# A change to a kernel

A Trainium2 kernel in raw Bass. Each change is traced through the code before it is run; then its result is given, and at the end why.

## The inputs

From the reference program:

~~~python
D_MODEL = 1024
BATCH = 1
SEQ = 256
DEPTH = 1
GRID_W = 64
CTX_LEN = 256
RMS_EPS = 1e-6
N_MOD = 6
NA_HEADS = 8
NA_HEAD_DIM = 64
NA_WIDTH = NA_HEADS * NA_HEAD_DIM
WIN_ROWS = 8
WIN_COLS = 16
NA_QCB = 16
NA_KCB = 32
HG_HEADS = 4
HG_DK = 128
HG_DV = 128
HG_KEY_WIDTH = HG_HEADS * HG_DK
HG_WIDTH = HG_HEADS * HG_DV
HG_CHUNK = 64
GQA_Q_HEADS = 8
GQA_KV_HEADS = 2
GQA_HEAD_DIM = 64
GQA_Q_WIDTH = GQA_Q_HEADS * GQA_HEAD_DIM
GQA_KV_WIDTH = GQA_KV_HEADS * GQA_HEAD_DIM
GQA_BLOCK = 128
ROPE_THETA = 10000.0
N_BRANCHES = 3
BRANCH_W = 512
N_GROUPS = 4
EXPERTS_PER_GROUP = 4
N_EXPERTS = N_GROUPS * EXPERTS_PER_GROUP
TOP_K = 2
EXPERT_HIDDEN = 512
IN_SPLITS = (NA_WIDTH, NA_WIDTH, NA_WIDTH,
             HG_KEY_WIDTH, HG_KEY_WIDTH, HG_KEY_WIDTH, HG_WIDTH, HG_WIDTH,
             GQA_Q_WIDTH, GQA_KV_WIDTH, GQA_KV_WIDTH,
             D_MODEL, D_MODEL, D_MODEL)
kernel_name = 'hybrid_na_hgrn2_gqa_hmoe_dit'
_drawn_inputs = setup_inputs
def setup_inputs(seed: int = 0) -> dict:
    key = jax.random.key(seed)
    ks = iter(jax.random.split(key, 32))
    d = D_MODEL
    def nrm(shape, s):
        return jax.random.normal(next(ks), shape, jnp.float32) * s
    return {
        'x': nrm((BATCH, SEQ, d), 1.0),
        'c': nrm((BATCH, d), 1.0),
        'ctx': nrm((BATCH, CTX_LEN, d), 1.0),
        'c_ctx': nrm((d,), 1.0),
        'w_ada': nrm((DEPTH, d, N_MOD * d), 0.5 * d ** -0.5),
        'b_ada': nrm((DEPTH, N_MOD * d), 0.02),
        'g_mix': 1.0 + nrm((DEPTH, d), 0.1),
        'g_ffn': 1.0 + nrm((DEPTH, d), 0.1),
        'w_in': nrm((DEPTH, d, IN_COLS), d ** -0.5),
        'na_rpb': nrm((DEPTH, NA_HEADS, 2 * WIN_ROWS - 1, 2 * WIN_COLS - 1), 0.1),
        'hg_lb_logits': nrm((DEPTH, 2, HG_KEY_WIDTH), 1.0),
        'hg_norm_g': 1.0 + nrm((DEPTH, HG_DV), 0.1),
        'gqa_qnorm_g': 1.0 + nrm((DEPTH, GQA_HEAD_DIM), 0.1),
        'gqa_knorm_g': 1.0 + nrm((DEPTH, GQA_HEAD_DIM), 0.1),
        'w_branch': nrm((DEPTH, N_BRANCHES, BRANCH_W, d), BRANCH_W ** -0.5),
        'w_out': nrm((DEPTH, d, d), d ** -0.5),
        'w_group_router': nrm((DEPTH, d, N_GROUPS), d ** -0.5),
        'b_group_router': nrm((DEPTH, N_GROUPS), 0.01),
        'w_expert_router': nrm((DEPTH, d, N_EXPERTS), d ** -0.5),
        'b_expert_router': nrm((DEPTH, N_EXPERTS), 0.01),
        'w_exp_gate': nrm((DEPTH, N_EXPERTS, d, EXPERT_HIDDEN), d ** -0.5),
        'w_exp_up': nrm((DEPTH, N_EXPERTS, d, EXPERT_HIDDEN), d ** -0.5),
        'w_exp_down': nrm((DEPTH, N_EXPERTS, EXPERT_HIDDEN, d), EXPERT_HIDDEN ** -0.5),
        'g_final': 1.0 + nrm((d,), 0.1),
    }
def setup_inputs(seed=0):
    import zlib
    import numpy as np
    out = dict(_drawn_inputs(seed))
    spreads = {}
    factors = {'b_ada': 3.642,
     'g_mix': 2.972,
     'na_rpb': 8.0,
     'hg_norm_g': 4.031,
     'gqa_qnorm_g': 8.0,
     'gqa_knorm_g': 8.0,
     'b_group_router': 53.874,
     'b_expert_router': 64.0,
     'g_ffn': 4.481}
    for name, (base, spread) in spreads.items():
        noise = np.random.default_rng([zlib.crc32(name.encode()), seed]).standard_normal(out[name].shape)
        drawn = base * np.exp(spread * noise) if base else spread * noise
        out[name] = jnp.asarray(drawn.astype(out[name].dtype))
    for name, factor in factors.items():
        out[name] = (out[name] * factor).astype(out[name].dtype)
    return out
~~~

## The kernel

This version passes the check below. Parts that the changes do not touch are left out, as marked.

~~~python
import numpy as np
import concourse.bass as bass
from concourse import mybir
from concourse.alu_op_type import AluOpType as ALU
from contextlib import ExitStack
F32 = mybir.dt.float32
I32 = mybir.dt.int32
I8 = mybir.dt.int8
U32 = mybir.dt.uint32
ACT = mybir.ActivationFunctionType
AX = mybir.AxisListType
P = 128
D = 1024
KD = D // P
L = 256
NT = L // P
GRID = 64
ROWS = L // GRID
WR, WC = 8, 16
HD = 64
NH = 8
HGH = 4
NE = 16
NG = 4
EPG = NE // NG
EH = 512
KH = EH // P
BW = NH * HD
CAP = 64
PAIRS = NE // 2
MAXPASS = L // CAP
EPS = 1e-6
QSCALE = HD ** -0.5
NEG = -1e30
# ... lines 35 to 41 stand in the diff
SLOTS = 10
SLOT = 4096
RING_SLOTS = (3, 4, 5, 6, 7, 0, 9, 8, 1, 2)
LAP = 2 * len(RING_SLOTS) + 3
PASS_SLOTS = ((3, 4), (0, 8), (1, 2))
LAST = PAIRS - 1
STORED = LAST * P
LOADS = 12 * PAIRS
SLOT_OF = [n % FSLOTS for n in range(len(FRONT))]
USES = [len([n for n in range(1, len(FRONT)) if SLOT_OF[n] == s]) for s in range(FSLOTS)]
MIXES = 4
MIX_K = KD // MIXES
def earlier(n):
    return [m for m in range(n) if SLOT_OF[m] == SLOT_OF[n]]
SEVEN = ("hi", "nk", "nv")
PRODUCTS = 6
def product_no(name, last):
    return PRODUCTS * SEVEN.index(name) + last
def sums_no(name, last):
    return 7 * SEVEN.index(name) + last
def operand_no(name, last):
    return 1 + 4 * SEVEN.index(name) + last
def group_fills(name):
    if name in SEVEN:
        return [(name, 0, "sums")]
    if name in ("ff", "fb"):
        n = 4
    elif name[:2] in ("br",):
        n = 4
    else:
        n = 2
    return [(name, i, "dve" if name[:2] in ("br", "ou") else "act") for i in range(n)]
FILLS = [f for g in FRONT if g[:3] != "out" for f in group_fills(g)]
# ... lines 75 to 87 stand in the diff
def multiplied(name):
    return max(n for n, f in enumerate(FILLS) if f[0] == name) + 1
def emptied(n):
    who = FILLS[n][2]
    return who, (7 if who == "sums" else 1) * sum(f[2] == who for f in FILLS[:n + 1])
UNITS = [(k, t, c) for k in ("na", "gq") for t in range(NT) for c in range(4)]
STEPS = len(UNITS)
FILLER = [n for n in range(fill_no("gq"), fill_no("br0"))]
FILLER_AT = {i: [] for i in range(STEPS)}
for _i, _n in enumerate(FILLER):
    FILLER_AT[_i * STEPS // len(FILLER)].append(_n)
G_STEP = [i for i in range(STEPS) if fill_no("gkv", 1) in FILLER_AT[i]][0]
GATE_FILLS = fill_no("gate5", 1)
LEVELS = 8
GQA_TURN = 2 * 4 - 1
SHARED = [("mix", g) for g in range(MIXES)] + [("kc", i) for i in range(4)]
SHARED += [(f"lev{v}", i) for v in range(LEVELS) for i in range(NT)] + [("s0", i) for i in range(2)]
SHARED += [("lev8", i) for i in range(2)] + [("o", i) for i in range(2)] + [("osq", i) for i in range(2)]
def ada_in_step(i):
    return [POOLED[i]] if 0 <= i < LOOP_SUMS else []
for _i in range(STEPS):
    SHARED += [("ada", g) for g in ada_in_step(_i)]
    if _i == GQA_TURN:
        SHARED += [("gqT", 0), ("gqT", 1), ("gkT", 0)]
    SHARED += [("pT", 2 * _i), ("pT", 2 * _i + 1)]
def shared_no(name, i=0):
    return SHARED.index((name, i))
def build(nc, d):
    ctx = ExitStack()
    with ctx:
        TOTAL = 56470
        sb = ctx.enter_context(nc.sbuf_tensor("sb", [P, TOTAL], F32))
        banks = [ctx.enter_context(nc.psum_tensor(f"bank{i}", [P, 512], F32)) for i in range(8)]
# ... lines 121 to 147 left out
        gkv = at(A0 + 11264, 4, 256)
# ... lines 149 to 156 left out
        w_sums = {"hi": [at(A0 + 1024 * i, 4, L) for i in range(2)]}
        w_sums["nk"] = w_sums["nv"] = [at(F0 + 2048 + 1024 * i, 4, L) for i in range(2)]
# ... lines 159 to 188 left out
        gq = at(C0 + 10240, NT, 512)
# ... lines 190 to 225 left out
        sums = keep(32)
# ... lines 227 to 248 left out
        ada_sum = {g: at(F0 + 4096 + 512 * i, 512) for i, g in enumerate(ROW_GROUPS)}
# ... lines 250 to 262 left out
        masks = ctx.enter_context(nc.sbuf_tensor("masks", [P, LEVELS - 1, P], I8))
# ... lines 264 to 278 left out
        out_by = {"act": sem("fill_out_act"), "dve": sem("fill_out_dve"), "sums": sem("fill_out_sums")}
# ... lines 280 to 326 left out
        def wait_emptied(eng, n):
            who, count_ = emptied(n)
            eng.wait_ge(out_by[who], count_)
        def w_part(name, fh, kh):
            w = slot[SLOT_OF[FRONT.index(name)]].rearrange("p (k f) -> p k f", f=512)
# ... lines 332 to 334 left out
        def out_part(name, fh, th):
            if name == "nk":
                return na_k[:, 2 * fh:2 * fh + 2, L * th:L * th + L]
            return (v_hg if name == "hi" else na_v)[:, 2 * th:2 * th + 2, 256 * fh:256 * fh + 256]
        def product_bank(name, m):
            if m in part_bank:
                return part_bank[m]
            return banks[(m == 4) != (name != "hi")]
# ... lines 343 to 363 left out
        def _(sp):
# ... lines 365 to 394 left out
            for n, name in enumerate(FRONT):
                if name == "ff":
                    continue
                if earlier(n):
                    sp.wait_ge(fill_ready, multiplied(FRONT[earlier(n)[-1]]))
# ... lines 400 to 415 left out
                cols = SLOT // 2 if name == "gkv" else SLOT
                s = SLOT_OF[n]
                sp.dma_start(slot[s][:, 0:cols], d["front_w"][n, :, 0:cols]).then_inc(w_in_[s], 16)
                if name == "hq":
# ... lines 420 to 423 left out
                if name == "gkv":
                    sp.wait_ge(part_ready, product_no("nv", 6))
                    sp.dma_start(na_bias, d["na_bias"]).then_inc(bias_in, 16)
                for q in PARTS_BEHIND.get(name, ()):
# ... lines 428 to 435 left out
            sp.wait_ge(out_by["dve"], 4)
# ... lines 437 to 440 left out
            sp.wait_ge(out_by["dve"], 12)
# ... lines 442 to 475 left out
        def _(pool):
            steps = [0]
            def link(ins):
                steps[0] += 1
                ins.then_inc(p_step, 1)
                pool.wait_ge(p_step, steps[0])
            pool.wait_ge(small_in, 16)
            for c_, s_, g in ((qcos, qsin, "gqn"), (kcos, ksin, "gkn")):
                gn = sm(g).unsqueeze(1).broadcast_to([P, NT, HD])
                gs = sm(g + "_swapped").unsqueeze(1).broadcast_to([P, NT, HD])
                pool.tensor_tensor(c_, sm("cos"), gn, ALU.mult)
                last = pool.tensor_tensor(s_, sm("sin"), gs, ALU.mult)
            last.then_inc(g_tab, 1)
            pool.wait_ge(h_ready, KD)
            link(pool.tensor_tensor(x_sums[0], x_part(0, 1), x_part(0, 0), ALU.subtract))
            link(pool.tensor_tensor(x_sums[1], x_part(1, 1), x_sums[0], ALU.subtract))
            pool.tensor_tensor(x_sums[2], x_part(1, 0), x_sums[1], ALU.subtract)
            pool.tensor_tensor(x_sums[3], x_part(1, 1), x_part(0, 1), ALU.subtract).then_inc(sums_ready, 1)
            def weight_sums(name):
                s = w_sums[name]
                g = FRONT.index(name)
                pool.wait_ge(w_in_[SLOT_OF[g]], 16 * len([m for m in earlier(g) + [g] if m]))
                if name == "nk":
                    pool.wait_ge(kc_ready, 1)
                if name == "nv":
                    pool.wait_ge(fill_ready, multiplied("nk"))
                pool.tensor_tensor(s[0], w_part(name, 1, 0), w_part(name, 1, 1), ALU.add).then_inc(sums_ready, 1)
                pool.wait_ge(sums_ready, operand_no(name, 1))
                pool.tensor_tensor(s[1], s[0], w_part(name, 0, 0), ALU.subtract).then_inc(sums_ready, 1)
                pool.tensor_tensor(w_part(name, 1, 0), w_part(name, 0, 0), w_part(name, 1, 0), ALU.subtract)\
                    .then_inc(sums_ready, 1)
            def last_weight_sum(name):
                pool.wait_ge(part_ready, product_no(name, 3))
                pool.wait_ge(sums_ready, operand_no(name, 3))
                pool.tensor_tensor(w_part(name, 0, 1), w_part(name, 0, 1), w_sums[name][1], ALU.subtract)\
# ... lines 511 to 527 stand in the diff
                if q == LOOP_SUMS * PARTS:
                    pool.wait_ge(xy_ready, LEVELS + 2)
# ... lines 530 to 536 stand in the diff
                    last = pool.tensor_tensor(w, w, cvec[:, k0:k0 + PART_K, 0:1].broadcast_to([P, PART_K, 512]), ALU.mult)
                link(last)
                if k0 == 0:
                    ins = pool.tensor_tensor(ada_sum[g], w[:, 0, :], w[:, 1, :], ALU.add)
                else:
                    link(pool.tensor_tensor(w[:, 0, :], w[:, 0, :], w[:, 1, :], ALU.add))
                    ins = pool.tensor_tensor(ada_sum[g], ada_sum[g], w[:, 0, :], ALU.add)
                ins.then_inc(ada_part_used, 1)
                pool.wait_ge(ada_part_used, q + 1)
                if q % PARTS == PARTS - 1:
                    pool.sem_inc(ada_summed, 1)
            pool.wait_ge(g_tab, 1)
            pool.wait_ge(g_rec, 1)
            rq = g_ms[:, 0:16].unsqueeze(2).broadcast_to([P, 16, HD])
            rk = g_ms[:, 16:24].rearrange("p (a b) -> p a b", b=2).unsqueeze(3).broadcast_to([P, 4, 2, HD])
            q16 = gq.rearrange("p t (h c) -> p (t h) c", c=HD)
            k4 = gkv[:, :, 0:128].rearrange("p t (h c) -> p t h c", c=HD)
            link(pool.tensor_tensor(q16, q16, rq, ALU.mult))
            link(pool.tensor_tensor(k4, k4, rk, ALU.mult))
            for x, rot, c_, s_, nh in ((gq, g_rot, qcos, qsin, NH), (gkv, k_rot, kcos, ksin, 2)):
                for t in range(NT):
                    xv = x[:, t, 0:nh * HD].rearrange("p (h a f c) -> p h a f c", a=2, f=2, c=16)
                    rv = rot[:, t, :].rearrange("p (h a f c) -> p h a f c", a=2, f=2, c=16)
                    sv = s_[:, t, :].rearrange("p (a f c) -> p a f c", a=2, f=2)
                    for f in range(2):
                        ins = pool.tensor_tensor(rv[:, :, :, f, :], xv[:, :, :, 1 - f, :],
                                                 sv[:, :, f, :].unsqueeze(1).broadcast_to([P, nh, 2, 16]), ALU.mult)
                    link(ins)
                    xh = x[:, t, 0:nh * HD].rearrange("p (h c) -> p h c", c=HD)
                    link(pool.tensor_tensor(xh, xh, c_[:, t, :].unsqueeze(1).broadcast_to([P, nh, HD]), ALU.mult))
                    link(pool.tensor_tensor(x[:, t, 0:nh * HD], x[:, t, 0:nh * HD], rot[:, t, :], ALU.add))
            kx = gkv[:, NT:4, 0:128].rearrange("p t (h c) -> p t h c", c=HD)
            gk = sm("gkn").unsqueeze(1).unsqueeze(1).broadcast_to([P, 2, 2, HD])
# ... lines 570 to 590 left out
        def _(act):
# ... lines 592 to 609 left out
            act.activation(lb_e, lb_e, ACT.Exp).then_inc(rooted, 1)
            def fill(n):
                name, i, who = FILLS[n]
                assert who == "act"
                ps = banks[BANK_OF[n]]
                act.wait_ge(fill_ready, n + 1)
                two = ps[:, :].rearrange("p (a b) -> p a b", a=2)
                done = out_by["act"]
                if name in ("ff", "fb"):
                    act.activation(forget[:, :, 4 * (name == "fb") + i, :], two, ACT.Sigmoid).then_inc(done, 1)
                elif name in ("hq", "hg"):
                    raw, sig = (QR, sig_q) if name == "hq" else (bT, sig_g)
                    act.activation(raw[:, 2 * i:2 * i + 2, :], two, ACT.Copy)
                    act.activation(sig[:, 2 * i:2 * i + 2, :], two, ACT.Sigmoid).then_inc(done, 1)
                elif name == "nq":
                    act.activation(na_q[:, 2 * i:2 * i + 2, :], two, ACT.Copy, scale=QSCALE).then_inc(done, 1)
                elif name == "gq":
                    act.activation(gq[:, i, :], ps[:, :], ACT.Copy).then_inc(done, 1)
                elif name == "gkv":
                    act.activation(gkv[:, 2 * i:2 * i + 2, :], two, ACT.Copy).then_inc(done, 1)
                elif name[:4] == "gate":
                    c = 4 * int(name[4:]) + 2 * i
                    if c == 0:
                        act.wait_ge(shared_out, shared_no("s0", 1) + 1)
                    act.activation(gates[:, c:c + 2, :], two, ACT.Copy).then_inc(done, 1)
            def level_keys(v):
                m = 1 << (v - 1)
                act.wait_ge(xy_ready, v + 1)
                dst = k_level.rearrange("p h l -> p (h l)").rearrange("p (b s m) -> p b s m", s=2, m=m)
                act.activation(dst, two_halves(A0 + 7168, 3 * HALF, m, HALF), ACT.Copy).then_inc(k_level_ready, 1)
            def copy_first(name):
                act.wait_ge(part_ready, product_no(name, 1))
                if name == "nv":
                    act.wait_ge(silu_hg, 2)
                act.activation(out_part(name, 0, 0), product_bank(name, 1)[:, :].rearrange("p (a b) -> p a b", a=2),
                               ACT.Copy).then_inc(part_copied, 1)
            for n in range(fill_no("hi")):
                fill(n)
            level_keys(1)
# ... lines 649 to 660 stand in the diff
            for i in range(2):
                act.wait_ge(shared_ready, shared_no("osq", i) + 1)
                act.activation(o_tmp[:, 2 * i:2 * i + 2, :],
                               shared[shared_no("osq", i) % 2][:, :].rearrange("p (a b) -> p a b", a=2),
                               ACT.Sqrt, bias=sm("eps"), scale=1.0 / P).then_inc(shared_out, 1)
            for i in range(STEPS):
                for e in range(2):
                    act.wait_ge(max_ready, 2 * i + e + 1)
                    if i:
                        act.wait_ge(shared_ready, shared_no("pT", 2 * i - 2 + e) + 1)
                    act.activation(probs[:, e, :], score[e][:, :], ACT.Exp, bias=nmax[:, 2 * i + e:2 * i + e + 1],
                                   accum_out=sums[:, 2 * i + e:2 * i + e + 1]).then_inc(exp_ready, 1)
                for n in FILLER_AT[i]:
                    fill(n)
                if i == G_STEP:
                    act.wait_ge(for_root, 2)
                    act.activation(g_ms, g_ms, ACT.Sqrt, bias=sm("eps"), scale=1.0 / HD).then_inc(rooted, 1)
            act.wait_ge(out_by["act"], emptied(GATE_FILLS)[1])
            for b in range(3):
                act.activation(gates[:, b * KD:(b + 1) * KD, :], gates[:, b * KD:(b + 1) * KD, :],
                               ACT.Sigmoid).then_inc(sig_gates, 1)
            act.activation(stat[:, 4:5], sm("eps"), ACT.Sqrt)
            for t in range(NT):
                for i in range(2):
                    u = 2 * t + i
                    cols = slice(512 * i, 512 * i + 512)
                    if u == 3:
                        act.wait_ge(xT_ready, 3)
                        act.activation(xT[1][0].rearrange("p a b -> p (a b)"), shared[0][:, :], ACT.Copy)\
                           .then_inc(xT_out["act"], 1)
                    act.wait_ge(x1_ready, u + 1 + (u == 3))
                    act.activation(score[u < 3][:, :], x_nat[:, t, cols], ACT.Square, accum_out=x1_part[:, u:u + 1])\
                       .then_inc(x1_sum, 1)
# ... lines 694 to 724 left out
                    with act.Fori(0, PAIRS) as j:
                        pair(p * PAIRS + j)
                act.wait_ge(later_passes, 1)
            act.activation(stat[:, 5:6], sm("eps"), ACT.Sqrt)
            for t in range(NT):
                act.wait_ge(scat_out, t + 1)
                squares(t, 0).then_inc(part_sum, 1)
            act.wait_ge(part_sum, NT)
            act.activation(fin_bias, fin_part[:, 0:NT], ACT.Identity, bias=sm("eps"), scale=1.0 / D)\
               .then_inc(fin_bias_ready, 1)
            for t in range(NT):
                act.wait_ge(scat_out, NT + t + 1)
                squares(t, 1).then_inc(part_sum, 1)
                act.wait_ge(part_sum, NT + t + 1)
                act.wait_ge(fin_bias_ready, 1)
                act.activation(stat[:, 2 + t:3 + t], fin_part[:, NT + t:NT + t + 1], ACT.Sqrt, bias=fin_bias[:, t:t + 1],
                               scale=1.0 / D).then_inc(fin_root, 1)
            for t in range(NT):
                act.wait_ge(xg_ready, t + 1)
                act.wait_ge(fin_rec, t + 1)
                act.activation(normed[:, t, 0:512], xg[:, t, :], ACT.Copy, scale=stat[:, 2 + t:3 + t])\
                   .then_inc(fin_by["act"], 1)
            act.wait_ge(fin_by["act"], NT)
            act.dma_start(d["out"][P:2 * P, 0:512], normed[:, 1, 0:512]).then_inc(stored, 16)
        @block.tensor
        def _(pe):
            def take_slot(n):
                pe.wait_ge(w_in_[SLOT_OF[n]], 16 * len([m for m in earlier(n) + [n] if m]))
            def lhs(w, k, c, width=512):
                return w[:, k * width + c:k * width + c + P]
            def fill(n, ks=range(KD)):
                name, i, _ = FILLS[n]
                ps = banks[BANK_OF[n]]
# ... lines 758 to 765 stand in the diff
                w = slot[SLOT_OF[g]]
                if i == 0:
                    take_slot(g)
                if name == "fb":
                    for k in range(KD):
                        ins = pe.matmul(ps[:, :], lhs(w, k, i * P), hT[:, k, :], start=(k == 0), stop=(k == KD - 1))
                elif name in ("hq", "hg", "nq") or name[:4] == "gate":
                    for c in range(2):
                        for k in range(KD):
                            ins = pe.matmul(ps[:, c * L:(c + 1) * L], lhs(w, k, (2 * i + c) * P), hT[:, k, 0:L],
                                            start=(k == 0), stop=(k == KD - 1))
                elif name == "gq":
                    for k in range(KD):
                        ins = pe.matmul(ps[:, :], hT[:, k, i * P:(i + 1) * P], w[:, k * 512:(k + 1) * 512],
                                        start=(k == 0), stop=(k == KD - 1))
                elif name == "gkv":
                    for c in range(2):
                        for k in range(KD):
                            t = 2 * i + c
                            ins = pe.matmul(ps[:, c * 256:(c + 1) * 256], hT[:, k, t * P:(t + 1) * P],
                                            w[:, k * 256:(k + 1) * 256], start=(k == 0), stop=(k == KD - 1))
                elif name[:2] == "br":
                    b = int(name[2])
                    src = (aT, bT, cT)[b]
                    for c in range(2):
                        for k in range(4):
                            ins = pe.matmul(ps[:, c * L:(c + 1) * L], lhs(w, k, (2 * i + c) * P, D), src[:, k, :],
                                            start=(k == 0), stop=(k == 3))
                elif name[:3] == "out":
                    for k in ks:
                        if name == "out0" and i == 0 and k % 2 == 0:
                            pe.wait_ge(out_by["dve"], 8 + k // 2 + 1)
                        ins = pe.matmul(ps[:, :], yT[:, k, i * P:(i + 1) * P], w[:, k * 512:(k + 1) * 512],
                                        start=(k == 0), stop=(k == KD - 1))
                if ks[-1] < KD - 1:
                    return
                ins.then_inc(fill_ready, 1)
            def part_product(name, m, w, x):
                for c in range(2):
                    o = product_bank(name, m)[:, c * L:(c + 1) * L]
                    for k in range(4):
                        own = slice(c * P, (c + 1) * P)
                        left, right = (w[:, k, own], x[:, k, :]) if name == "nk" else (x[:, k, own], w[:, k, :])
                        ins = pe.matmul(o, left, right, start=(k == 0), stop=(k == 3))
                ins.then_inc(fill_ready if m == 3 else part_ready, 1)
# ... lines 811 to 817 stand in the diff
                if name == "nv":
                    wait_emptied(pe, fill_no("nk"))
# ... lines 820 to 829 stand in the diff
            def sixth(name):
                pe.wait_ge(sums_ready, operand_no(name, 2))
                part_product(name, 6, w_sums[name][1], x_sums[1])
            def seventh(name):
                pe.wait_ge(sums_ready, operand_no(name, 3))
                part_product(name, 7, w_part(name, 1, 0), x_sums[3])
            def fifth(name):
                part_product(name, 5, w_sums[name][0], x_sums[0])
            def third(name):
                pe.wait_ge(sums_ready, operand_no(name, 4))
                pe.wait_ge(part_copied, SEVEN.index(name) + 1)
                part_product(name, 3, w_part(name, 0, 1), x_part(1, 1))
            def take_shared(n):
                if n >= 2:
                    pe.wait_ge(shared_out, n - 1)
                return shared[n % 2]
            def level(v):
                pe.wait_ge(xy_ready, v + 1)
                pe.wait_ge(k_level_ready, v)
                for t in range(NT):
                    ps = take_shared(shared_no(f"lev{v}", t))
                    for h in range(HGH):
                        o = h * L + t * P
                        if v == 0:
                            kk, qq = k_both[:, h, t * P:(t + 1) * P], QR[:, h, t * P:(t + 1) * P]
                        else:
                            kk = k_level[:, h, t * P:(t + 1) * P]
                            qq = two_halves(A0 + 7168 + HALF + o, HALF, 1 << (v - 1), P)
                        ins = pe.matmul(ps[:, h * P:(h + 1) * P], kk, qq, start=True, stop=True)
                    ins.then_inc(shared_ready, 1)
            def across():
                pe.wait_ge(xy_ready, LEVELS + 1)
# ... lines 862 to 876 left out
            def ctx_state():
                pe.wait_ge(shared_out, shared_no("kc", 3) + 1)
                wait_emptied(pe, fill_no("hi"))
                for dr in range(2):
                    ps = take_shared(shared_no("s0", dr))
                    for h in range(HGH):
                        for t in range(NT):
                            ins = pe.matmul(ps[:, h * P:(h + 1) * P], kc_tile(dr, t, h), v_hg[:, NT + t, h * P:(h + 1) * P],
                                            start=(t == 0), stop=(t == NT - 1))
                    ins.then_inc(shared_ready, 1)
# ... lines 887 to 889 left out
            def outputs():
                pe.wait_ge(xy_ready, LEVELS + 2)
# ... lines 892 to 911 left out
            def turn_gqa_queries():
                pe.wait_ge(gqa_ready, 1)
                for i in range(2):
                    ps = take_shared(shared_no("gqT", i))
                    for r in range(2):
                        for t in range(NT):
                            src = gq[:, t, (2 * i + r) * P:(2 * i + r + 1) * P]
                            ins = pe.transpose(ps[:, r * L + t * P:r * L + (t + 1) * P], src, ident)
                    ins.then_inc(shared_ready, 1)
            def turn_gqa_keys():
                ps = take_shared(shared_no("gkT"))
                for t in range(4):
                    ins = pe.transpose(ps[:, t * P:(t + 1) * P], gkv[:, t, 0:P], ident)
# ... lines 925 to 951 left out
            def values(i):
                kind, t, c = UNITS[i]
                if i == 0:
                    wait_emptied(pe, fill_no("nv"))
# ... lines 956 to 958 left out
                for j in range(4):
                    for e in range(2):
                        v = na_v[:, j, (2 * c + e) * HD:(2 * c + e + 1) * HD] if kind == "na" else \
                            gkv[:, j, P + e * HD:P + (e + 1) * HD]
# ... lines 963 to 984 left out
            warm_up(WARM[0])
            for k in range(KD):
                pe.wait_ge(sq_by["dve" if k % 2 else "act"], k // 2 + 1)
                ins = pe.matmul(pv_bank[:, :], ones_now, sq[:, k, :], start=(k == 0), stop=(k == KD - 1))
            ins.then_inc(rms_ready, 1)
            warm_up(WARM[1])
            pe.wait_ge(c_ready, 1)
            pe.wait_ge(first_in, 16)
            mix(0)
            warm_up(WARM[2])
            mix_turn(0)
            warm_up(WARM[3])
            for k in range(KD):
                g = k // MIX_K
                pe.wait_ge(h_ready, k + 1)
                if k % 2 == 0:
                    pe.wait_ge(ff_in[k // 2], 16)
                for i in range(4):
                    if (k % MIX_K, i) == (0, 1) and g + 1 < MIXES:
                        mix(g + 1)
                    if (k % MIX_K, i) == (1, 0) and g + 1 < MIXES:
                        mix_turn(g + 1)
                    if k == 0 and i == 3:
                        pe.wait_ge(rms_root, 1)
                    ins = pe.matmul(banks[BANK_OF[i]][:, :], lhs(slot[0], k, i * P), hT[:, k, :],
                                    start=(k == 0), stop=(k == KD - 1))
                    if k == KD - 1:
                        ins.then_inc(fill_ready, 1)
            pe.wait_ge(small_in, 16)
            for n in range(4, fill_no("hg", 1)):
                fill(n)
            ctx_keys((0, 1))
# ... lines 1017 to 1046 stand in the diff
            second("nv")
            outputs()
            sixth("nv")
            seventh("nv")
            fifth("nv")
            third("nv")
            square_sums()
            wait_emptied(pe, fill_no("nq", 1))
            pe.wait_ge(out_by["sums"], sums_no("nv", 3))
            for i in range(STEPS):
                if i == 2 * 4:
                    pe.wait_ge(shared_out, shared_no("gkT") + 1)
                scores(i)
                for g in ada_in_step(i):
                    ada_turn(g)
                if i:
                    values(i - 1)
                if i == GQA_TURN:
                    turn_gqa_queries()
                for n in FILLER_AT[i]:
                    fill(n)
                if i == GQA_TURN:
                    turn_gqa_keys()
                turn_probs(i)
            pe.wait_ge(pv_out, 2)
            fill(fill_no("br0", 0))
            values(STEPS - 1)
            for b in range(3):
                if b == 1:
                    pe.wait_ge(b_ready, 1)
                elif b == 2:
                    pe.wait_ge(pv_out, 4)
                for i in range(b == 0, 4):
                    fill(fill_no(f"br{b}", i))
# ... lines 1081 to 1112 left out
            first_out = fill_no("out0")
            for n in range(first_out, first_out + 2):
                fill(n)
            fill(first_out + 2, range(0, 4))
            turn_tokens(0, 0)
            turn_tokens(0, 1)
            fill(first_out + 2, range(4, KD))
            route(0, 0)
            route(0, 1)
            def last_columns(p):
                n = first_out + 3
                ps = (banks[BANK_OF[n]], score[0])[p]
                if p == 0:
                    pe.wait_ge(x1_ready, 1)
                w = slot[SLOT_OF[FRONT.index("out1")]]
# ... lines 1128 to 1159 left out
            for i, g in enumerate(POOLED[LOOP_SUMS:]):
# ... lines 1161 to 1290 left out
        def _(dve):
# ... lines 1292 to 1347 left out
            for dr in range(2):
                name = ("ff", "fb")[dr]
                for h in range(HGH):
                    j = dr * 4 + h
                    dve.wait_ge(out_by["act"], emptied(fill_no(name, h))[1])
# ... lines 1353 to 1374 left out
            dve.wait_ge(out_by["act"], emptied(fill_no("hq", 1))[1])
# ... lines 1376 to 1384 left out
            dve.wait_ge(out_by["act"], emptied(fill_no("hg", 1))[1])
# ... lines 1386 to 1398 left out
            def join(v):
# ... lines 1400 to 1409 left out
                if v < LEVELS:
# ... lines 1411 to 1415 left out
            dve.wait_ge(rows_cleared, 16 * 2 * NT)
            T_of = [at(F0, 2048)]
            for v in range(1, LEVELS):
                size = 2048 >> v
                T_of.append(at(C0 if v % 2 else F0, size))
            T_of.append(at(C0, 2048 >> LEVELS))
            out_sums = out_by["sums"]
            def add_product(name, step, m, at_product, dst, src):
                if m == 3:
                    dve.wait_ge(fill_ready, multiplied(name))
                else:
                    dve.wait_ge(part_ready, product_no(name, at_product))
                if step > 1:
                    dve.wait_ge(out_sums, sums_no(name, step - 1))
                ps = product_bank(name, m)[:, :].rearrange("p (a b) -> p a b", a=2)
                dve.tensor_tensor(out_part(name, *dst), ps, out_part(name, *src), ALU.add).then_inc(out_sums, 1)
            def sums_of_first(name):
                dve.wait_ge(part_copied, SEVEN.index(name) + 1)
                add_product(name, 1, 6, 4, (0, 1), (0, 0))
                add_product(name, 2, 2, 3, (0, 0), (0, 0))
            def sums_of_seventh(name):
                add_product(name, 3, 7, 5, (1, 1), (0, 1))
                add_product(name, 4, 4, 2, (1, 0), (1, 1))
            def sums_of_fifth(name):
                add_product(name, 5, 5, 6, (1, 1), (1, 1))
                add_product(name, 6, 5, 6, (0, 1), (0, 1))
            def sum_of_third(name):
                add_product(name, 7, 3, 7, (0, 1), (0, 1))
            dve.wait_ge(masks_in, 16)
            products(0)
            for v in range(1, LEVELS):
                products(v)
# ... lines 1448 to 1468 stand in the diff
            dve.wait_ge(xy_ready, LEVELS + 1)
            join(LEVELS)
            for q in range(2):
                shared_copy(shared_no("o", q), o_sb[:, 2 * q:2 * q + 2, :].rearrange("p a b -> p (a b)"))
            sums_of_first("nv")
            sums_of_seventh("nv")
            sums_of_fifth("nv")
            sum_of_third("nv")
            def o_reciprocal(i):
                dve.wait_ge(shared_out, shared_no("osq", i) + 1)
                half = o_tmp[:, 2 * i:2 * i + 2, :]
                dve.reciprocal(half, half).then_inc(o_rec, 1)
            def o_reciprocal_0():
                o_reciprocal(0)
            def o_reciprocal_1():
                o_reciprocal(1)
            def o_scaled():
                dve.wait_ge(o_rec, 2)
                link(dve.tensor_tensor(o_sb, o_sb, o_tmp, ALU.mult))
                dve.scalar_tensor_tensor(out=bT, in0=o_sb, scalar=sm("hg_g"), in1=bT, op0=ALU.mult, op1=ALU.mult)\
                   .then_inc(b_ready, 1)
            def gqa_squares():
                wait_emptied(dve, fill_no("gkv", 1))
                q = gq.rearrange("p t n -> p (t n)")
                dve.tensor_tensor(g_sq[:, 0:1024], q, q, ALU.mult)
                k = gkv[:, :, 0:P]
                link(dve.tensor_tensor(g_sq[:, 1024:1536].rearrange("p (a b) -> p a b", b=P), k, k, ALU.mult))
                dve.tensor_reduce(g_ms, g_sq.rearrange("p (a b) -> p a b", b=HD), AX.X, ALU.add).then_inc(for_root, 1)
            def gqa_norms():
                dve.wait_ge(rooted, 2)
                link(dve.reciprocal(g_ms, g_ms))
                dve.tensor_scalar(g_ms[:, 0:16], g_ms[:, 0:16], QSCALE, None, ALU.mult).then_inc(g_rec, 1)
# ... lines 1501 to 1513 left out
            def normalise(i):
                dve.wait_ge(exp_ready, 2 * i + 2)
                r = sums[:, 2 * i:2 * i + 2]
# ... lines 1517 to 1554 left out
            dve_out = out_by["dve"]
            for n in range(fill_no("br0"), fill_no("out0")):
                b, i = int(FILLS[n][0][2]), FILLS[n][1]
# ... lines 1558 to 1560 left out
                ps = banks[BANK_OF[n]][:, :].rearrange("p (a b) -> p a b", a=2)
# ... lines 1562 to 1573 left out
            def residual(n):
                i, t = int(FILLS[n][0][3]), FILLS[n][1]
                cols = slice(512 * i, 512 * i + 512)
                dve.wait_ge(fill_ready, n + 1)
                y = banks[BANK_OF[n]][:, :]
# ... lines 1579 to 1591 left out
            first_out = fill_no("out0")
# ... lines 1593 to 1625 left out
            for p in range(2):
                cols = slice(512 + 256 * p, 768 + 256 * p)
                if p == 0:
                    dve.wait_ge(fill_ready, len(FILLS))
                else:
                    dve.wait_ge(last_out, 1)
                y = (banks[BANK_OF[first_out + 3]], score[0])[p][:, 0:256]
# ... lines 1633 to 1706 left out
            def rows_of_tokens(n):
                dve.wait_ge(token_sum, n + 1)
                halves = [slice(e * CAP, (e + 1) * CAP) for e in range(2)]
                for e, part in enumerate(halves):
# ... lines 1711 to 1713 left out
                for e, part in enumerate(halves):
# ... lines 1715 to 1829 left out
def level_masks():
    i = np.arange(P)
    out = np.zeros((P, LEVELS - 1, P), np.int8)
    for v in range(LEVELS - 1):
# ... lines 1834 to 1856 left out
def kernel(**inputs):
# ... lines 1858 to 1865 left out
    for name, n in (("nq", 512), ("nk", 512), ("nv", 512), ("hq", 512), ("ff", 512), ("fb", 512), ("hi", 512),
                    ("hg", 512), ("gq", 512), ("gkv", 256), ("gate", 3 * D)):
        part[name] = w_in[:, at_:at_ + n]
        at_ += n
    part["gq"] = part["gq"].reshape(D, 2, NH // 2, HD).transpose(0, 2, 1, 3).reshape(D, NH * HD)
# ... lines 1871 to 1873 left out
    for name in FRONT:
        if name[:4] == "gate":
            s = gate[int(name[4:])]
        elif name == "gkv":
            s = np.zeros((P, SLOT), np.float32)
            s[:, 0:SLOT // 2] = weight_slots(part["gkv"], 256)[0]
# ... lines 1880 to 1928 left out
~~~

## The check

Each version is built for the chip and then run in the instruction-level simulator with its race detector on. The run must end, and the outputs must be finite and agree with the reference within bounds. A version can fail by a data race, a semaphore race, a deadlock, NaN or inf, wrong values, a read of memory that it has not written, or a refusal by the build. The simulator fills memory that was never written with NaN and refuses most reads of bytes that still belong to an earlier tile.

## Change 1, to the kernel above

~~~diff
--- before.py
+++ after.py
@@ -35,7 +35,7 @@
 RB = ROWS + 2
 GCOLS = 8
 ROUTES = GCOLS + NE
-FRONT = ["ff", "fb", "hq", "hg", "hi", "nk", "nq", "nv", "gq", "gkv"]
+FRONT = ["ff", "fb", "hq", "hg", "nq", "hi", "nk", "nv", "gq", "gkv"]
 FRONT += [f"gate{i}" for i in range(6)]
 FRONT += ["br0", "br1", "br2", "out0", "out1"]
 FSLOTS = 3
@@ -75,13 +75,13 @@
 FILLS += [(f"out{i}", t, "dve") for t in range(NT) for i in range(2)]
 PBANKS = 3
 WARM = (7, 4, 1, 3)
-BANK_OF = [{("ff", 3): 7, ("nq", 0): 0, ("nq", 1): 2}.get(f[:2], n % PBANKS) for n, f in enumerate(FILLS)]
+BANK_OF = [7 if f[:2] == ("ff", 3) else n % PBANKS for n, f in enumerate(FILLS)]
 ROW_GROUPS = (4, 5, 10, 11)
 POOLED = (6, 7, 8, 9, 4, 5, 10, 11)
 LOOP_SUMS = 6
 PARTS = 4
 PART_K = KD // PARTS
-PARTS_BEHIND = {name: range(4 * i, 4 * i + 4) for i, name in enumerate(("hq", "hg", "hi", "nk", "nq", "nv"))}
+PARTS_BEHIND = {name: range(4 * i, 4 * i + 4) for i, name in enumerate(("hq", "hg", "nq", "hi", "nk", "nv"))}
 PARTS_BEHIND["gq"], PARTS_BEHIND["gate0"] = range(24, 26), range(26, 32)
 def fill_no(name, i=0):
     return [f[:2] for f in FILLS].index((name, i))
@@ -511,17 +511,17 @@
                     .then_inc(sums_ready, 1)
             pool.wait_ge(c_ready, 1)
             for q in range(PARTS * len(POOLED)):
-                if q == 9:
+                if q == 13:
                     weight_sums("hi")
-                if q == 12:
+                if q == 16:
                     last_weight_sum("hi")
-                if q == 14:
+                if q == 18:
                     weight_sums("nk")
-                if q == 16:
+                if q == 21:
                     last_weight_sum("nk")
-                if q == 20:
+                if q == 24:
                     weight_sums("nv")
-                if q == 24:
+                if q == 26:
                     last_weight_sum("nv")
                 g, k0 = POOLED[q // PARTS], q % PARTS * PART_K
                 pool.wait_ge(ada_in[q % 2], 16 * (q // 2 + 1))
@@ -530,7 +530,7 @@
                 if q == 4 * PARTS:
                     pool.wait_ge(shared_out, shared_no("kc", 3) + 1)
                 w = ada_part[q % 2].rearrange("p (k c) -> p k c", k=PART_K)
-                if 11 <= q < 20:
+                if 5 <= q < 20:
                     for k in range(PART_K):
                         last = pool.tensor_scalar(w[:, k, :], w[:, k, :], cvec[:, k0 + k, 0:1], None, ALU.mult)
                 else:
@@ -649,12 +649,12 @@
             for v in range(LEVELS):
                 if 0 < v < LEVELS - 1:
                     level_keys(v + 1)
-                if v == 1:
+                if v < 2:
+                    fill(fill_no("nq", v))
+                if v == 3:
                     copy_first("hi")
-                if v == 4:
+                if v == 6:
                     copy_first("nk")
-            fill(fill_no("nq", 0))
-            fill(fill_no("nq", 1))
             copy_first("nv")
             act.wait_ge(shared_out, shared_no("o", 1) + 1)
             act.activation(o_tmp, o_sb, ACT.Square).then_inc(o_sq, 1)
@@ -758,8 +758,6 @@
                 before = [m for m in range(n) if BANK_OF[m] == BANK_OF[n]]
                 if before and ks[0] == 0:
                     wait_emptied(pe, before[-1])
-                if name == "nq":
-                    pe.wait_ge(out_by["sums"], sums_no("nk", 4))
                 if name == "gq":
                     wait_emptied(pe, fill_no("nv"))
                 g = FRONT.index(name)
@@ -811,7 +809,7 @@
             def first(name):
                 take_slot(FRONT.index(name))
                 if name == "hi":
-                    wait_emptied(pe, fill_no("hg", 1))
+                    wait_emptied(pe, fill_no("nq", 0))
                     pe.wait_ge(mix_out, MIXES)
                 if name == "nk":
                     pe.wait_ge(out_by["sums"], sums_no("hi", 4))
@@ -820,10 +818,10 @@
                 part_product(name, 1, w_part(name, 0, 0), x_part(0, 0))
             def fourth(name):
                 pe.wait_ge(sums_ready, 1)
+                if name == "hi":
+                    wait_emptied(pe, fill_no("nq", 1))
                 if name == "nk":
                     wait_emptied(pe, fill_no("hi"))
-                if name == "nv":
-                    wait_emptied(pe, fill_no("nq", 1))
                 part_product(name, 4, w_part(name, 1, 1), x_sums[2])
             def second(name):
                 part_product(name, 2, w_part(name, 0, 1), x_part(1, 0))
@@ -1017,30 +1015,30 @@
             fill(fill_no("hg", 1))
             ctx_keys((2, 3))
             level(0)
+            fill(fill_no("nq", 0))
+            level(1)
+            fill(fill_no("nq", 1))
+            level(2)
             first("hi")
             fourth("hi")
-            level(1)
+            level(3)
             second("hi")
             sixth("hi")
-            level(2)
+            level(4)
             seventh("hi")
             fifth("hi")
-            level(3)
+            level(5)
             third("hi")
             first("nk")
-            level(4)
+            level(6)
             fourth("nk")
             second("nk")
-            level(5)
+            level(7)
             sixth("nk")
             seventh("nk")
-            level(6)
+            ctx_state()
             fifth("nk")
             third("nk")
-            level(7)
-            fill(fill_no("nq", 0))
-            ctx_state()
-            fill(fill_no("nq", 1))
             across()
             first("nv")
             fourth("nv")
@@ -1448,21 +1446,18 @@
                 dve.wait_ge(v_step, steps[0])
                 dve.wait_ge(xy_ready, v + 1)
                 join(v)
-                if v == 2:
+                if v == 4:
                     sums_of_first("hi")
                     sums_of_seventh("hi")
-                if v == 3:
+                if v == 5:
                     sums_of_fifth("hi")
                     sum_of_third("hi")
-                if v == 5:
-                    sums_of_first("nk")
-                if v == 6:
-                    sums_of_seventh("nk")
-                    sums_of_fifth("nk")
-                if v == LEVELS - 1:
-                    sum_of_third("nk")
+            sums_of_first("nk")
+            sums_of_seventh("nk")
             for q in range(2):
                 shared_copy(shared_no("s0", q), S0[:, 4 * q:4 * q + 4, :].rearrange("p a b -> p (a b)"))
+            sums_of_fifth("nk")
+            sum_of_third("nk")
             for dr in range(2):
                 shared_copy(shared_no("lev8", dr), AT[:, NT + dr, :])
             dve.wait_ge(v_step, steps[0])
~~~

### Trace

1. The diff in order.
   - `FRONT` moves "nq" ahead of "hi"; `SLOT_OF`, `FILLS` and everything indexed by them shift.
   - `BANK_OF` drops the two "nq" overrides; `PARTS_BEHIND` follows the new order.
   - Pool: the q values of `weight_sums` and `last_weight_sum` move; the `tensor_scalar` range becomes 5 <= q < 20.
   - ACT: the level loop fills "nq" at v = 0 and 1, `copy_first` moves to v = 3 and 6, and the two trailing "nq" fills go.
   - PE `fill`: the "nq" wait on `out_by["sums"]` goes. `first("hi")` and `fourth("hi")` wait on nq 0 and nq 1; `fourth("nv")` loses its nq wait.
   - PE main order: level 0, nq 0, level 1, nq 1, level 2, then the "hi" products, and so on.
   - DVE: the sums of "hi" and "nk" come later.

2. Numbering. `group_fills` gives ff 0-3, fb 4-7, hq 8-9, hg 10-11, nq 12-13, hi 14, nk 15, nv 16, gq 17-18, gkv 19-20. PE raises `fill_ready` through the fills and through each m == 3 product. The new PE order gives nq 0 the value 13, nq 1 14, hi 15, nk 16, nv 17. This matches `multiplied` and `n + 1`.

3. Slots. Does each weight land in a free slot? n % 3 gives hg 0, nq 1, hi 2, nk 0, nv 1, gq 2, gkv 0. SP waits `multiplied(FRONT[earlier(n)[-1]])`: hi waits 10 (hq), nk waits 12 (hg), nv waits 14 (nq), gq waits 15 (hi). All precede the overwrite, so slot reuse closes.

4. Banks. nq 0 takes bank 0, whose last fill is hq 1 (9). nq 1 takes bank 1, whose last fill is hg 0 (10). Both are covered by `wait_emptied(pe, before[-1])`. Outside `part_bank`, whose definition is left out, "hi" uses bank 1 for m = 4 and bank 0 otherwise. `wait_emptied(pe, fill_no("nq", 0))` guards product 1, and the nq 1 wait guards product 4. For "nk", product 1 follows `sums_no("hi", 4)` and product 4 follows hi emptied. For "nv", `wait_emptied(pe, fill_no("nk"))` in `first` covers the bank whose wait was removed. The removed nq wait protected banks that "nk" was using; nq now comes before "nk". The bank question closes on the printed lines.

5. Pool. Can it stall? `weight_sums("hi")` at q == 13 needs the hi load, which SP issues ahead of parts 12-15. The nk load precedes part 16, so q == 18 is fine. `last_weight_sum("nv")` at q == 26 now stands after the q == 24 wait `xy_ready, LEVELS + 2`. PE needs operand 4 only in `third("nv")`, after `outputs()`, which itself waits on that same value. At q == 26 the call stands before the wait on `ada_in`, so the gate0 load, which waits on nv, is not needed first. That order closes. `5 <= q < 20` changes only the form of the same multiplication; its operands have the same dtype and place as before.

6. ACT, printed lines before the hunk: `for n in range(fill_no("hi")): fill(n)` and then `level_keys(1)`. Neither is changed. Before the change `fill_no("hi")` was 12, so the loop covered fills 0-11. By step 2 it is now 14. The loop covers 12 and 13, both halves of nq, ahead of `level_keys(1)`. The new lines `if v < 2: fill(fill_no("nq", v))` would then run the same two fills once more.

7. Does the early pass merely wait a while? `fill(12)` waits `act.wait_ge(fill_ready, 13)`. PE reaches nq 0 after `level(0)`, which needs `xy_ready` 1 and `k_level_ready` 0, so nothing from `level_keys` is needed. PE issues nq 0, `fill_ready` becomes 13, and ACT copies it and raises `out_by["act"]` to 13.

8. `fill(13)` waits `fill_ready` >= 14. The fourteenth increment belongs to nq 1 on PE, which is issued after `level(1)`. `level(1)` starts with `pe.wait_ge(xy_ready, 2)` and `pe.wait_ge(k_level_ready, 1)`. In the printed code `k_level_ready` is raised only by the activation in `level_keys`, and its first increment is `level_keys(1)`, which stands behind `fill(13)` in the ACT stream.
   - ACT: stopped at `fill_ready` >= 14, count 13.
   - PE: stopped at `k_level_ready` >= 1, count 0.

9. Could either wait be met another way? `fill_ready` is raised by PE only, in the printed lines in `fill`, in the ff block of the main stream and by `third`; each increment that could give 14 lies behind `level(1)`. A stream does not pass its own wait. The Trainium skill's architecture page says each engine has its own instruction stream and that they synchronise only through semaphores. Nothing in the other streams supplies either count.

10. Beyond the stop. Had the cycle not been there, the repeated nq fills would leave `out_by["act"]` two counts ahead of `emptied`: after four nq fills it would read 16 where 14 is expected, so later waits on gq and gkv could pass before their copies. This point is not reached. The placement of `na_q`, now written earlier, is in lines left out; its first half is written before the stop, and an overlap there cannot be read off the page.

11. DVE needs no separate fault: it will starve at its first need of a later level product. Pool will stop too, because `last_weight_sum("hi")` at q == 16 waits on a product PE never issues.

12. Weighing: the cycle of steps 6 to 8 is fixed by program order and holds on every schedule. The surplus increments of step 10 lie behind it. The overlap of `na_q` is only possible. The forecast is a hang of ACT and PE at the second nq fill and level 1.

Verdict before the run: it deadlocks (chance of passing: 2 in 100).

### Result

The version deadlocked.

~~~text
DeadlockException: Deadlock detected!
simulate(): machine quiescent with 17 timeline(s) still parked — deadlock:
  core 0 I-116: parked on SemWait { wait: SyncWait { sync_type: semaphore, id: 154, ant_name: Some("ada_part_used"), wait_mode: sem_ge_imm, wait_value: Some(17), wait_reg: None }, receive_overhead_ns: 0 }
  core 0 I-1452: parked on SemWait { wait: SyncWait { sync_type: semaphore, id: 175, ant_name: Some("k_level_ready"), wait_mode: sem_ge_imm, wait_value: Some(1), wait_reg: None }, receive_overhead_ns: 12 }
  core 0 I-3820: parked on SemWait { wait: SyncWait { sync_type: semaphore, id: 160, ant_name: Some("shared_ready"), wait_mode: sem_ge_imm, wait_value: Some(11), wait_reg: None }, receive_overhead_ns: 11 }
  core 0 I-555: parked on SemWait { wait: SyncWait { sync_type: semaphore, id: 167, ant_name: Some("part_products_ready"), wait_mode: sem_ge_imm, wait_value: Some(3), wait_reg: None }, receive_overhead_ns: 8 }
  core 0 I-840: parked on SemWait { wait: SyncWait { sync_type: semaphore, id: 156, ant_name: Some("fill_ready"), wait_mode: sem_ge_imm, wait_value: Some(14), wait_reg: None }, receive_overhead_ns: 8 }
[cut]
~~~

## Trying a fix

Steps 6 to 8 found it: ACT's `fill(13)` is parked at `fill_ready` 14, PE's `level(1)` at `k_level_ready` 1. The early ACT loop must end before "nq", leaving both fills to the level loop; that also removes step 10's surplus counts. The message is cut.

~~~diff
--- before.py
+++ after.py
@@ -644,5 +644,5 @@
                 act.activation(out_part(name, 0, 0), product_bank(name, 1)[:, :].rearrange("p (a b) -> p a b", a=2),
                                ACT.Copy).then_inc(part_copied, 1)
-            for n in range(fill_no("hi")):
+            for n in range(fill_no("nq")):
                 fill(n)
             level_keys(1)
~~~

ACT now runs fills 0 to 11, then `level_keys(1)`, so PE passes `level(1)` and issues nq 1 before ACT waits for it. Each nq fill runs once, so `out_by["act"]` agrees with `emptied`. The later product and sum positions move with the PE order. The remaining risk is memory: `na_q` and the "hi" sums are live at other times, and their neighbours are partly in left-out lines. Chance of passing: 79 in 100.

The patched version passed the check.

The run confirms that ACT and PE pass the old stop and that every later wait is met; the patched version was not run on a chip. No printed wait makes PE issue nq 1 before ACT waits for it, as the forecast has it: ACT may be waiting already, and it is enough that `level_keys(1)` now stands ahead of that wait. The patch cures the fault by restoring the order that the change needs, with no added wait, and gives up no part of the change. The other moved hunks passed only together, so none is proven alone. The forecast's memory risk rested on left-out lines, as it says, and the check found no fault there.

## Why change 1 failed

The deciding rule comes from the code and a skill page: each engine runs its own stream in order, and no wait is met by an increment behind it. Before the change "nq" stood after "hi" in `FRONT`, so the same bound kept both nq fills behind `level_keys(1)`. A chip would be harmed too: the Trainium skill's page on debugging hangs names unsatisfiable semaphore waits as a cause of a hang.

The trace in hindsight. Steps 6 to 8 decided it, with the loop bound of 14 and the counts 13 and 0 at the two stopped waits. The message also bears out step 11: `shared_ready` 11 is the first level 1 product, on which DVE likely waits, and `part_products_ready` 3 matches Pool's `product_no("hi", 3)`. Step 10's surplus was not reached, and the patched version does not have it, since its early loop ends at fill 11. Step 4 left `part_bank` open and step 10 the placement of `na_q`, both on left-out lines; the deadlock settles neither, and the patched version passed with the same bank map and the same fill order.

To carry over. When a change reorders a list that also numbers work, recount each unchanged loop bounded by an index into it, and check that no engine now waits for a later item ahead of an increment that the item's producer needs.
